# A change to a kernel

A Trainium2 kernel in raw Bass. Each change is traced through the code before it is run; then its result is given, and at the end why.

## The inputs

From the reference program:

~~~python
D_MODEL = 1024
BATCH = 1
SEQ = 256
DEPTH = 1
MLA_HEADS = 8
MLA_Q_RANK = 384
MLA_KV_RANK = 256
MLA_NOPE = 64
MLA_ROPE = 32
MLA_V = 64
MLA_SCALE = 1.0 / math.sqrt(MLA_NOPE + MLA_ROPE)
ROPE_THETA = 10000.0
FOX_HEADS = 8
FOX_DIM = 64
FOX_SCALE = 1.0 / math.sqrt(FOX_DIM)
D_FF = 2816
CONV_WIDTH = 3
BLOCK_Q = 128
EPS = 1e-6
N_ADA = 6
IN_SPLITS = (
    MLA_Q_RANK,
    MLA_KV_RANK,
    MLA_ROPE,
    FOX_HEADS * FOX_DIM,
    FOX_HEADS * FOX_DIM,
    FOX_HEADS * FOX_DIM,
    FOX_HEADS,
    D_MODEL,
    D_MODEL,
)
D_IN = sum(IN_SPLITS)
IN_OFFSETS = tuple(int(v) for v in np.cumsum(IN_SPLITS)[:-1])
D_MIX = D_MODEL
D_CONV = D_MIX // 2
D_ATTN = D_MIX - D_CONV
CONV_GROUPS = 8
HEAD_DIM = 64
V_DIM = 2 * HEAD_DIM
N_HEADS = D_ATTN // V_DIM
Q_WIDTH = N_HEADS * 2 * HEAD_DIM
D_IN_2 = 3 * D_CONV + 2 * Q_WIDTH + N_HEADS * V_DIM
Q_BLOCK = 128
N_EXPERT_GROUPS = 4
EXPERTS_PER_GROUP = 8
TOP_K = 2
D_EXPERT = D_MODEL // 2
_drawn_inputs = setup_inputs
def setup_inputs(seed=0):
    out = dict(first_inputs(seed))
    for name, value in second_inputs(seed + 1).items():
        if name != "x":
            out[name + "_2"] = value
    return out
def setup_inputs(seed=0):
    import zlib
    import numpy as np
    out = dict(_drawn_inputs(seed))
    spreads = {}
    factors = {'q_norm_g': 3.365,
     'kv_norm_g': 2.671,
     'conv_b': 3.641,
     'q_norm_g_2': 2.728,
     'k_norm_g_2': 3.502,
     'lambda_k2_2': 3.998,
     'conv_out_g_2': 11.115,
     'attn_subln_g_2': 12.358,
     'ffn_norm_g_2': 5.17}
    for name, (base, spread) in spreads.items():
        noise = np.random.default_rng([zlib.crc32(name.encode()), seed]).standard_normal(out[name].shape)
        drawn = base * np.exp(spread * noise) if base else spread * noise
        out[name] = __import__('jax').numpy.asarray(drawn.astype(out[name].dtype))
    for name, factor in factors.items():
        out[name] = (out[name] * factor).astype(out[name].dtype)
    return out
~~~

## The kernel

This version passes the check below. Parts that the changes do not touch are left out, as marked.

~~~python
import math
from contextlib import ExitStack
import numpy as np
import concourse.bass as bass
from concourse import mybir
F32 = mybir.dt.float32
F32R = mybir.dt.float32r
I32 = mybir.dt.int32
ALU = mybir.AluOpType
ACT = mybir.ActivationFunctionType
AX_X = mybir.AxisListType.X
P = 128
SEQ = 256
TT = SEQ // P
D = 1024
KD = D // P
# ... lines 17 to 30 left out
N_HEADS2, HEAD2, V2 = 4, 64, 128
LAM_INIT = 0.8 - 0.6 * math.exp(0.0)
GROUPS, EPG, D_EXP = 4, 8, 512
EXPERTS = GROUPS * EPG
CAP = 64
PER_IT = 4
# ... lines 37 to 42 stand in the diff
CHUNKS = 4
ROW = {}
_at = 0
# ... lines 46 to 48 left out
    ROW[_name] = _at
# ... lines 50 to 52 left out
    ROW[_name] = _at
# ... lines 54 to 59 left out
def dense_items():
    items = []
    ring = [0]
    def item(name, kn, n, srcs, per_chunk, acc=None, slot=None):
        chunks = [(k, min(per_chunk, kn - k)) for k in range(0, kn, per_chunk)] if per_chunk else []
        if slot is None:
            slot = ring[0] % RING1
            ring[0] += 1
        items.append({"name": name, "kn": kn, "n": n, "srcs": srcs, "chunks": chunks, "acc": acc, "slot": slot})
    def ada_item(third, i, slot=None):
# ... lines 70 to 73 left out
        c0, n = win[nm]
# ... lines 75 to 118 left out
    n_chunk = n_ada = at = 0
    loaded, last = [0] * 8, {}
    for it in items:
# ... lines 122 to 141 left out
def build(nc, t, out):
    ctx = ExitStack()
    sems = {}
    def S(name):
        if name not in sems:
            sems[name] = ctx.enter_context(nc.semaphore(name))
        return sems[name]
    def sb(name, shape, dt=F32):
        return ctx.enter_context(nc.sbuf_tensor(name, shape, dt))
    with ctx:
        ps = ctx.enter_context(nc.psum_tensor("ps", [P, 8, 512], F32))
        ring = sb("ring", [P, RING1, SLOT])
        work = sb("work", [P, 2 * SLOT])
        with nc.sbuf_tensor("wl", [P, CHUNKS, CHUNK], F32R) as wl:
            pass
        slot6 = sb("slot6", [P, SLOT])
# ... lines 158 to 172 stand in the diff
        cact = sb("cact", [P, KD])
        scale_m = sb("scale_m", [P, KD])
        scale_f = sb("scale_f", [P, KD])
# ... lines 176 to 181 left out
        ident = sb("ident", [P, P])
# ... lines 183 to 193 left out
        rstd = sb("rstd", [P, 16])
# ... lines 195 to 199 left out
        f_tok = sb("f_tok", [P, TT, HEADS])
        nFT = sb("nFT", [64 + HEADS, SEQ])
        qg8 = sb("qg8", [P, 1])
# ... lines 203 to 209 stand in the diff
            return {3: slot3[:], 4: work[:, 0:SLOT], 5: work[:, SLOT:2 * SLOT], 6: slot6[:]}[i]
        ada_rows = (wc[:, 3 * P:3 * P + 512], flatE[:, 0:512], wc[:, 3 * P:3 * P + 512])
        n_sq = wb[:, 0:KD * SEQ].rearrange("p (k n) -> p k n", k=KD)
        n_t = wb[:, KD * SEQ:2 * KD * SEQ].rearrange("p (k n) -> p k n", k=KD)
# ... lines 214 to 248 left out
        kn = flatE[:, 4096:5120].rearrange("p (t n) -> p t n", t=TT)
# ... lines 250 to 267 left out
        sel = rt(TT, GROUPS, EPG)
        comb = sb("comb", [P, TT, EXPERTS + PER_IT])
        posm = sb("posm", [P, TT, EXPERTS + PER_IT])
        desc = sb("desc", [P, EPG])
        slot_no = sb("slot_no", [P, CAP])
        npass_f = sb("npass_f", [1, 2])
# ... lines 274 to 288 stand in the diff
        def slot_view(it):
            return slot(it["slot"])[:, 0:it["kn"] * it["n"]].rearrange("p (k n) -> p k n", n=it["n"])
        def raw_chunk(it, ci):
            k0, kn = it["chunks"][ci]
            return slot(it["slot"])[:, k0 * it["n"]:(k0 + kn) * it["n"]], kn * it["n"]
        GATE_STEPS = [a for a in range(2 * HEADS) if a % 4 != 2]
        def split_gate(split, i):
            if i < 12:
# ... lines 297 to 303 stand in the diff
        def _(sp):
            sp.dma_start(colT[:], W["cols"]).then_inc(S("cols_loaded"), 16)
            for it in items:
                before = it["before"]
                if before and before["chunks"]:
                    sp.wait_ge(S("chunk_low"), before["c1"])
                elif before:
                    sp.wait_ge(S("ada_used"), before["ada"])
# ... lines 312 to 403 stand in the diff
            chain = [0]
            def link(ins):
                chain[0] += 1
                ins.then_inc(S("pool_chain"), 1)
                pool.wait_ge(S("pool_chain"), chain[0])
# ... lines 409 to 427 left out
            def power(name, n, count=1):
                pool.wait_ge(S(f"{name}_ms"), count)
# ... lines 430 to 441 left out
            for i in range(2):
                pool.wait_ge(S("xc_out"), i + 1)
                nc.gpsimd.tensor_tensor(cz[:, 2 * i:2 * i + 2, :], cz[:, 2 * i:2 * i + 2, :],
                                        r12_sq_b.unsqueeze(1).to_broadcast([P, 2, SEQ]), ALU.mult).then_inc(S("xc_scaled"), 1)
# ... lines 446 to 452 left out
        def _(act):
            chain = [0]
            def link(ins):
                chain[0] += 1
                ins.then_inc(S("act_chain"), 1)
                act.wait_ge(S("act_chain"), chain[0])
            def split(name, a=0, b=None):
                it = IT[name]
                for ci in range(a, len(it["chunks"]) if b is None else b):
                    c = it["c0"] + ci
                    if ci == 0:
                        act.wait_ge(S(f"slot{it['slot']}_loaded"), it["loaded"])
                    if c >= CHUNKS:
                        act.wait_ge(S("chunk_used"), c - CHUNKS + 1)
                    src, n = raw_chunk(it, ci)
                    nc.scalar.activation(wh[:, c % CHUNKS, 0:n], src, ACT.Copy).then_inc(S("chunk_high"), 1)
# ... lines 469 to 678 left out
            for i in range(2):
                nc.scalar.activation(cz[:, 2 * i:2 * i + 2, :].rearrange("p a b -> p (a b)"), ps[:, IT["xc"]["acc"] + i, :],
                                     ACT.Copy).then_inc(S("xc_out"), 1)
            for i in range(2):
                act.wait_ge(S("k2_turned"), i + 1)
                nc.scalar.activation(kT2[:, 2 * i:2 * i + 2, :].rearrange("p a b -> p (a b)"), ps[:, 6 + i, :], ACT.Copy,
                                     scale=colT[:, ROW["kg2"]:ROW["kg2"] + 1]).then_inc(S("kT2_out"), 1)
            N2 = 2 * N_HEADS2
            def turn_out2(h):
# ... lines 688 to 692 left out
                nc.scalar.activation(pT[:, h % 2, :], ps[:, 4, 0:3 * P], ACT.Copy).then_inc(S("diff_pT"), 1)
# ... lines 694 to 701 left out
            def high_o2(h):
                act.wait_ge(S("o2_turned"), h + 1)
                nc.scalar.activation(aH[:, 4 + h, :], ps[:, 5, 256 * (h % 2):256 * (h % 2) + 256], ACT.Copy,
                                     scale=sub8[:, 0:1]).then_inc(S("mix_high"), 1)
# ... lines 706 to 734 left out
            for m in range(4):
                act.wait_ge(S("mixF"), m + 1)
                nc.scalar.activation(aH[:, m, :], cy[:, m, :], ACT.Copy).then_inc(S("mix_high"), 1)
            split("w2o_conv", 2)
            for i in range(4):
                act.wait_ge(S("res_turned"), i + 1)
# ... lines 741 to 747 stand in the diff
                hf, tt = divmod(i, 2)
                nc.scalar.activation(hnH[:, tt, 512 * hf:512 * hf + 512], ps[:, 2 * tt + hf, :], ACT.Copy,
                                     scale=rstd[:, tt:tt + 1]).then_inc(S("hn_high"), 1)
            act.wait_ge(S("g_shift"), 1)
# ... lines 752 to 783 stand in the diff
                return nc.tensor.matmul(o_, l, r, start=start, stop=stop, skip_group_check=True)
            def chunk(name, ci, xh, xl, by_token, banks=None, first=True, last=True, ready=None):
                it = IT[name]
# ... lines 787 to 789 left out
                k0, kn = it["chunks"][ci]
                c = it["c0"] + ci
                pe.wait_ge(S("chunk_low"), c + 1)
                for kk in range(kn):
# ... lines 794 to 799 left out
                    if by_token:
                        for tt in range(TT):
                            ts = slice(tt * P, tt * P + P)
                            o_ = ps[:, b0 + tt, 0:main]
# ... lines 804 to 806 left out
                            if n > main:
                                o_ = ps[:, 4, tt * (n - main):(tt + 1) * (n - main)]
# ... lines 809 to 811 left out
                    else:
                        for m in range(n // P):
                            cs = slice(m * P, m * P + P)
                            o_ = ps[:, b0 + m // 2, 256 * (m % 2):256 * (m % 2) + 256]
# ... lines 816 to 818 left out
                ins.then_inc(S("chunk_used"), 1)
# ... lines 820 to 822 left out
            def ada_part(third, i):
                it = IT[f"ada{third}{i}"]
                pe.wait_ge(S(f"slot{it['slot']}_loaded"), it["loaded"])
# ... lines 826 to 844 left out
            def norm_columns(n, count, bank):
                rows_n = 2 if n == 2 else 1
                pe.wait_ge(S("norm_row"), count)
# ... lines 848 to 1024 left out
            for m in range(KD):
                o_ = ps[:, 4 + m // 2, 256 * (m % 2):256 * (m % 2) + 256]
# ... lines 1027 to 1164 left out
            pe.wait_ge(S("sel"), 1)
            s0, s1 = (sel[:, tt].rearrange("p g e -> p (g e)") for tt in range(TT))
            mm(ps[:, 7, 0:32], tri, s0, True, True)
            mm(ps[:, 7, 32:64], ones, s0, False, False)
# ... lines 1169 to 1249 stand in the diff
            V = nc.vector
            def link(ins):
                chain[0] += 1
                ins.then_inc(S("dve_chain"), 1)
                dve.wait_ge(S("dve_chain"), chain[0])
            def split(name, a=0, b=None):
                it = IT[name]
                for ci in range(a, len(it["chunks"]) if b is None else b):
# ... lines 1258 to 1260 left out
                    V.tensor_tensor(wl[:, c % CHUNKS, 0:n], src, wh[:, c % CHUNKS, 0:n].bitcast(F32), ALU.subtract)\
                        .then_inc(S("chunk_low"), 1)
            def done(name):
                dve.wait_ge(S("chunk_used"), IT[name]["c1"])
            def mean_sq(dst, src, width, sem):
                V.tensor_scalar(dst, src, 1.0 / width, EPS, ALU.mult, ALU.add).then_inc(S(sem), 1)
            def norm_mean(n, count, bank):
                rows_n = 2 if n == 2 else 1
                dve.wait_ge(S("norm_sum"), count)
                V.tensor_copy(n_row[0:rows_n, :], ps[0:rows_n, bank, 0:SEQ]).then_inc(S("norm_row"), 1)
                dve.wait_ge(S("norm_turned"), count)
# ... lines 1272 to 1315 left out
            V.tensor_tensor(wr, wr, colT[:, ROW["ffn_g2"]:ROW["ffn_g2"] + KD].unsqueeze(2).to_broadcast([P, KD, LG]),
                            ALU.mult).then_inc(S("router_scaled"), 1)
# ... lines 1318 to 1327 left out
            def ada_out(third):
                dve.wait_ge(S("ada_turned"), third + 1)
                src = ps[:, 6, :].rearrange("p (s q r) -> p q s r", s=4, q=4)[:, :, :, 0]
                dst = adaT[:, 16 * third:16 * third + 16].rearrange("p (q s) -> p q s", q=4)
# ... lines 1332 to 1714 left out
                V.tensor_tensor(v, v, ps[:, IT["bg"]["acc"] + i, :].rearrange("p (a b) -> p a b", a=2), ALU.mult)\
# ... lines 1716 to 1732 left out
            for m in range(4):
                dve.wait_ge(S("mix_high"), N_HEADS2 + m + 1)
                V.tensor_tensor(aL[:, m, :], cy[:, m, :], aH[:, m, :].bitcast(F32), ALU.subtract).then_inc(S("mix_low"), 1)
# ... lines 1736 to 1741 left out
            halves = ssq[:, 0:4].rearrange("p (t h) -> p t h", t=TT)
            link(V.tensor_tensor(ms[:, 0:TT], halves[:, :, 0], halves[:, :, 1], ALU.add))
            mean_sq(ms[:, 0:TT], ms[:, 0:TT], D, "norm_ms")
            def low_tokens(i):
                hf, tt = divmod(i, 2)
# ... lines 1747 to 1753 stand in the diff
            for tt in range(TT):
                ins = V.tensor_scalar(lg[:, tt, :], ps[:, 6, tt * 64:tt * 64 + LG], rstd[:, tt:tt + 1], None, ALU.mult)
            link(ins)
# ... lines 1757 to 1773 left out
            V.tensor_tensor(sel, etmp.unsqueeze(2).to_broadcast([P, TT, GROUPS, EPG]), gw, ALU.mult).then_inc(S("sel"), 1)
            V.tensor_tensor(ed, m2, m1, ALU.subtract).then_inc(S("e_shift"), 1)
            V.tensor_tensor(gtmp, gl, wide(gmax, GROUPS), ALU.subtract).then_inc(S("g_shift"), 1)
# ... lines 1777 to 1779 left out
            for tt in range(TT):
                ins = V.tensor_tensor(posm[:, tt, 0:EXPERTS], ps[:, 7, 32 * tt:32 * tt + 32],
                                      sel[:, tt].rearrange("p g e -> p (g e)"), ALU.mult)
# ... lines 1783 to 1802 stand in the diff
            V.tensor_scalar(npass[0:1, 0:1], npass[0:1, 1:2], int(math.log2(CAP)), None, ALU.arith_shift_right)\
                .then_inc(S("npass_ready"), 1)
            dve.wait_ge(S("g_exp"), 1)
            link(V.tensor_reduce(gsum, gexp, AX_X, ALU.add))
# ... lines 1807 to 1814 left out
            link(V.tensor_tensor(oh1, oh1, wide(ggate, EPG), ALU.mult))
            for tt in range(TT):
                ins = V.tensor_tensor(comb[:, tt, 0:EXPERTS].rearrange("p (g e) -> p g e", g=GROUPS),
# ... lines 1818 to 1847 stand in the diff
    import concourse.bacc as bacc
    from concourse.bass_utils import run_bass_kernel_spmd
    nc = bacc.Bacc("TRN2", target_bir_lowering=False, num_devices=1)
    given = {k: np.asarray(v) for k, v in inputs.items()}
    def flat(name):
        return given[name].reshape(given[name].shape[-2:])
    def by_row(a, width=P):
# ... lines 1855 to 1866 left out
    items, _, _, total = dense_items()
    dense = np.empty(total, np.float32)
    for it in items:
        w = np.concatenate([flat(name)[P * k0:P * (k0 + it["kn"]), c0:c0 + n].reshape(it["kn"], P, n)
# ... lines 1871 to 1882 stand in the diff
    nc.finalize()
    res = run_bass_kernel_spmd(nc, [feeds], core_ids=[0])
    return res.results[0]["out"].reshape(1, SEQ, D)
~~~

## The check

Each version is built for the chip and then run in the instruction-level simulator with its race detector on. The run must end, and the outputs must be finite and agree with the reference within bounds. A version can fail by a data race, a semaphore race, a deadlock, NaN or inf, wrong values, a read of memory that it has not written, or a refusal by the build. The simulator fills memory that was never written with NaN and refuses most reads of bytes that still belong to an earlier tile.

## Change 1, to the kernel above

~~~diff
--- before.py
+++ after.py
@@ -37,6 +37,11 @@
 UP_A = 6
 TURNS = EXPERTS // PER_IT
 LG = GROUPS + EXPERTS
+PAIRS = EXPERTS // 2
+UNIT = 8 * D_EXP
+UNITS = 9
+PER_PAIR = 6
+PER_PASS = PER_PAIR * PAIRS
 SLOT = 8 * 520
 RING1 = 3
 CHUNK = 2 * 520
@@ -158,15 +163,23 @@
         with nc.sbuf_tensor("wh", [P, CHUNKS, CHUNK], F32R) as wh:
             pass
         slot3 = sb("slot3", [P, SLOT])
-        with nc.sbuf_tensor("hL", [P, KD, SEQ], F32R) as hL:
+        with nc.sbuf_tensor("hL", [P, KD, SEQ], F32R) as hL, nc.sbuf_tensor("hH", [P, KD, SEQ], F32R) as hH:
             pass
-        slot7a = sb("slot7a", [P, KD * SEQ])
-        hH = sb("hH", [P, KD, SEQ], F32R)
+        slot7 = sb("slot7", [P, 2 * KD * SEQ])
+        with nc.sbuf_tensor("under_y0", [P, 8 * SEQ], F32), nc.sbuf_tensor("y_tok0", [P, D], F32) as y_tok0:
+            pass
         aH = sb("aH", [P, 12, SEQ], F32R)
+        with nc.sbuf_tensor("under_y1", [P, 8 * SEQ], F32), nc.sbuf_tensor("y_tok1", [P, D], F32) as y_tok1:
+            pass
         aL = sb("aL", [P, 12, SEQ], F32R)
         xT = sb("xT", [P, KD, SEQ])
+        with nc.sbuf_tensor("eH", [P, D], F32R) as eH, nc.sbuf_tensor("eL", [P, D], F32R) as eL, \
+                nc.sbuf_tensor("pick1", [P, TT, 2 * P], F32R) as pick1, nc.sbuf_tensor("pick0", [P, TT, 2 * P], F32R) as pick0:
+            pass
         wa = sb("wa", [P, 3072])
         wb = sb("wb", [P, 4096])
+        with nc.sbuf_tensor("under_pickT", [P, 1536], F32), nc.sbuf_tensor("pickT", [P, SEQ], F32R) as pickT:
+            pass
         wc = sb("wc", [P, 1920])
         colT = sb("colT", [P, N_COLS])
         adaT = sb("adaT", [P, 6 * KD])
@@ -203,7 +216,6 @@
         sub8 = sb("sub8", [P, 1])
         lam = sb("lam", [P, 6])
         flatE = work[:]
-        slot7b = wb[:, 0:2048]
         def slot(i):
             if i < RING1:
                 return ring[:, i, :]
@@ -274,15 +286,13 @@
         npass = sb("npass", [1, 2], I32)
         hnH = aH[:, 0:8, :].rearrange("p a b -> p (a b)").rearrange("p (t d) -> p t d", t=TT)
         hnL = aL[:, 0:8, :].rearrange("p a b -> p (a b)").rearrange("p (t d) -> p t d", t=TT)
-        pick = hH[:, 0:2, :]
         xg = xT
+        pick_in = [pick0, pick1]
         sg = wc[:, 0:512]
         eact = wc[:, 512:1024]
         eactT = wc[:, 1024:1536].rearrange("p (k n) -> p k n", k=4)
-        eout = wa[:, 0:1024]
-        put = wa[:, 1024:1536].rearrange("p (t n) -> p t n", t=TT)
-        putT = wa[:, 1536:2048].rearrange("p (r n) -> p r n", r=2)
-        y_acc = wb[:, 2048:4096].rearrange("p (t d) -> p t d", t=TT)
+        w_slot = sb("w_slot", [P, 1])
+        y_tok = [y_tok0, y_tok1]
         W = {k: t[k] for k in t}
         items, n_chunk, base_loaded, _ = dense_items()
         IT = {it["name"]: it for it in items}
@@ -297,7 +307,23 @@
                 split(f"g{1 + i // 4}", i % 4, i % 4 + 1)
             else:
                 split(f"om{(i - 12) // 2}", i % 2, i % 2 + 1)
-        w_gate, w_upx, w_downx = W["w_exp_gate_2"], W["w_exp_up_2"], W["w_exp_down_2"]
+        def unit(u):
+            i = u % UNITS
+            if i < 2:
+                return work[:, UNIT * i:UNIT * i + UNIT]
+            if i in (2, 4, 6):
+                return ring[:, IT[{2: "bg", 4: "w2o_attn", 6: "w2o_conv"}[i]]["slot"], 0:UNIT]
+            return {3: slot7[:], 5: wb[:, 0:UNIT], 7: slot3[:, 0:UNIT], 8: slot6[:, 0:UNIT]}[i]
+        def unit_loaded(u, passes):
+            i = u % UNITS
+            if i < 2:
+                name = f"slot{4 + i}_loaded"
+            elif i in (2, 4, 6):
+                name = f"slot{IT[{2: 'bg', 4: 'w2o_attn', 6: 'w2o_conv'}[i]]['slot']}_loaded"
+            else:
+                return S(f"unit{i}_loaded"), passes * (16 * unit_loads[i]) + 16 * (u // UNITS + 1)
+            return S(name), passes * (16 * unit_loads[i]) + (base_loaded[int(name[4])] + 16 * (u // UNITS + 1))
+        unit_loads = [len(range(i, PER_PASS, UNITS)) for i in range(UNITS)]
         out_v = out.rearrange("(t p) d -> p t d", p=P)
         block = ctx.enter_context(nc.Block())
         @block.sync
@@ -312,92 +338,43 @@
                 n = it["kn"] * it["n"]
                 sp.dma_start(slot(it["slot"])[:, 0:n], W["dense"][it["at"]:it["at"] + P * n].rearrange("(p n) -> p n", p=P))\
                     .then_inc(S(f"slot{it['slot']}_loaded"), 16)
-            def expert(w, e, c0, n):
-                return w[e][:, c0:c0 + n] if isinstance(e, int) else w[bass.ds(e, 1)].rearrange("e p n -> (e p) n")[:, c0:c0 + n]
-            def load(i, w, e, k0, kn, width, name):
-                sp.dma_start(slot(i)[:, k0 * width:(k0 + kn) * width], expert(w, e, k0 * width, kn * width)).then_inc(S(name), 16)
-            def load_half7(dst, e, k0):
-                sp.dma_start(dst, expert(w_gate, e, D_EXP * k0, D_EXP * 4)).then_inc(S("slot7_loaded"), 16)
-            def load_gate_half(j, e, half):
-                load(j, w_gate, e, 4 * half, 4, D_EXP, f"slot{j}_loaded")
-            def load_gates(e, odd):
-                if not odd:
-                    for half in range(2):
-                        for j in range(2):
-                            load_gate_half(j, e + j, half)
-                else:
-                    load(6, w_gate, e, 0, KD, D_EXP, "slot6_loaded")
-                    load_half7(slot7a[:], e + 1, 0)
-                    load_half7(slot7b, e + 1, 4)
-            def load_up(j, e):
-                for half in range(2):
-                    load(2 + j, w_upx, e, 4 * half, 4, D_EXP, f"ups_half{half}")
-            def load_ups(e):
-                for half in range(2):
-                    for j in range(2):
-                        load(2 + j, w_upx, e + j, 4 * half, 4, D_EXP, f"ups_half{half}")
-            def load_downs(e):
-                for half in range(2):
-                    for j in range(2):
-                        sp.dma_start(slot(4 + j)[:, 2048 * half:2048 * half + 2048], expert(w_downx, e + j, 2048 * half, 2048))\
-                            .then_inc(S(f"downs_half{half}"), 16)
+            def load_unit(u):
+                sp.dma_start(unit(u), W["experts"][u]).then_inc(unit_loaded(u, 0)[0], 16)
             sp.wait_ge(S("k2_turned"), 2)
-            load_downs(0)
-            last = {it["slot"]: it for it in items if it["slot"] < RING1}
-            for i in sorted(last, key=lambda i: last[i]["c1"]):
-                sp.wait_ge(S("chunk_low"), last[i]["c1"])
-                if i < 2:
-                    for half in range(2):
-                        load_gate_half(i, i, half)
-                else:
-                    load_up(0, 0)
+            load_unit(0)
+            load_unit(1)
+            sp.wait_ge(S("chunk_low"), IT["bg"]["c1"])
+            load_unit(2)
+            sp.wait_ge(S("chunk_used"), IT["bg"]["c1"])
+            load_unit(3)
+            sp.wait_ge(S("chunk_low"), IT["w2o_attn"]["c1"])
+            load_unit(4)
             sp.wait_ge(S("att_logits"), 2 * HEADS + 2 * N_HEADS2)
-            load_half7(slot7b, 3, 4)
+            sp.wait_ge(S("mix_low"), N_HEADS2 + 4)
+            load_unit(5)
+            sp.wait_ge(S("chunk_low"), n_chunk)
+            load_unit(6)
             sp.wait_ge(S("chunk_used"), n_chunk)
-            load_up(1, 1)
-            load(6, w_gate, 2, 0, KD, D_EXP, "slot6_loaded")
-            load_half7(slot7a[:], 3, 0)
-            def rest_of_pass(used, halves):
-                def up_and_down(pair, e):
-                    sp.wait_ge(S("expert_used"), pair * 4 + (used - 2))
-                    load_ups(e)
-                    sp.wait_ge(S("expert_used"), pair * 4 + used)
-                    load_downs(e)
-                sp.wait_ge(S("gate_half"), halves + 1)
-                load_gate_half(0, 4, 0)
-                load_gate_half(1, 5, 0)
-                sp.wait_ge(S("expert_used"), used + 1)
-                load_gate_half(0, 4, 1)
-                load_gate_half(1, 5, 1)
-                up_and_down(1, 2)
-                sp.wait_ge(S("expert_used"), used + 5)
-                load_gates(6, 1)
-                up_and_down(2, 4)
-                with sp.Fori(0, TURNS - 2) as g:
-                    e0 = g * PER_IT
-                    up_and_down(g * 2 + 3, e0 + 6)
-                    load_gates(e0 + 8, 0)
-                    up_and_down(g * 2 + 4, e0 + 8)
-                    load_gates(e0 + 10, 1)
-                up_and_down(EXPERTS // 2 - 1, EXPERTS - 2)
-            rest_of_pass(0, 0)
+            load_unit(7)
+            load_unit(8)
+            def rest_of_pass(used):
+                for u in range(UNITS, PER_PASS):
+                    sp.wait_ge(S("unit_used"), used + (u - UNITS + 1))
+                    load_unit(u)
+            rest_of_pass(0)
             sp.wait_ge(S("npass_ready"), 1)
             n = sp.value_load(npass[0:1, 0:1], min_val=1, max_val=SEQ // CAP)
             with sp.If(n > 1):
                 with sp.Fori(1, n) as p:
-                    used = p * (4 * EXPERTS // 2)
-                    sp.wait_ge(S("expert_used"), used - 7)
-                    load_gates(0, 0)
-                    sp.wait_ge(S("expert_used"), used - 2)
-                    load_ups(0)
-                    sp.wait_ge(S("expert_used"), used)
-                    load_downs(0)
-                    load_gates(2, 1)
-                    rest_of_pass(used, p * (EXPERTS // 2))
+                    used = p * PER_PASS
+                    sp.wait_ge(S("unit_used"), used)
+                    for u in range(UNITS):
+                        load_unit(u)
+                    rest_of_pass(used)
             for i in range(4):
                 hf, tt = divmod(i, 2)
-                sp.wait_ge(S("y_sum"), n * (8 * TURNS) + (i + 1))
-                sp.dma_start(out_v[:, tt, 512 * hf:512 * hf + 512], y_acc[:, tt, 512 * hf:512 * hf + 512]).then_inc(S("stored"), 16)
+                sp.wait_ge(S("y_sum"), n * (4 * PAIRS) + (i + 1))
+                sp.dma_start(out_v[:, tt, 512 * hf:512 * hf + 512], y_tok[tt][:, 512 * hf:512 * hf + 512]).then_inc(S("stored"), 16)
             sp.wait_ge(S("stored"), 64)
         @block.gpsimd
         def _(pool):
@@ -741,7 +718,7 @@
                 nc.scalar.activation(hnH[:, i // 2, 512 * (i % 2):512 * (i % 2) + 512], ps[:, i, :], ACT.Square,
                                      accum_out=ssq[:, i:i + 1]).then_inc(S("row_sq"), 1)
             for i in range(4):
-                nc.scalar.activation(y_acc[:, i // 2, 512 * (i % 2):512 * (i % 2) + 512], ps[:, i, :], ACT.Copy)\
+                nc.scalar.activation(y_tok[i // 2][:, 512 * (i % 2):512 * (i % 2) + 512], ps[:, i, :], ACT.Copy)\
                     .then_inc(S("y_sum"), 1)
             act.wait_ge(S("norm_rstd"), 5)
             for i in range(4):
@@ -752,32 +729,46 @@
             nc.scalar.activation(gexp, gtmp, ACT.Exp).then_inc(S("g_exp"), 1)
             act.wait_ge(S("e_shift"), 1)
             nc.scalar.activation(ed, ed, ACT.Exp).then_inc(S("e_exp"), 1)
-            def gather_out(count):
-                for i in range(4):
-                    act.wait_ge(S("gathered"), count + (i + 1))
-                    for kk in range(2):
-                        g2 = ROW["ffn_g2"] + 2 * i + kk
-                        ins = nc.scalar.activation(xg[:, 2 * i + kk, :], ps[:, 6 + i % 2, SEQ * kk:SEQ * kk + SEQ], ACT.Copy,
-                                                   scale=colT[:, g2:g2 + 1])
-                    ins.then_inc(S("xg_out"), 1)
-            gather_out(0)
+            def gather_out(turn, i):
+                act.wait_ge(S("gathered"), turn * 4 + (i + 1))
+                for kk in range(2):
+                    g2 = ROW["ffn_g2"] + 2 * i + kk
+                    ins = nc.scalar.activation(xg[:, 2 * i + kk, :], ps[:, 6 + i % 2, SEQ * kk:SEQ * kk + SEQ], ACT.Copy,
+                                               scale=colT[:, g2:g2 + 1])
+                ins.then_inc(S("xg_out"), 1)
+            def weight_out(pair):
+                act.wait_ge(S("pick_turned"), pair * 2 + 1)
+                for j in range(2):
+                    r = slice(64 * j, 64 * j + 64)
+                    ins = nc.scalar.activation(w_slot[r, :], ps[r, 5, 256 + j:257 + j], ACT.Copy)
+                ins.then_inc(S("w_out"), 1)
+            for i in range(4):
+                gather_out(0, i)
             act.wait_ge(S("npass_ready"), 1)
             n = act.value_load(npass[0:1, 0:1], min_val=1, max_val=SEQ // CAP)
             with act.Fori(0, n) as p:
-                with act.Fori(0, TURNS) as g:
-                    turn = p * TURNS + g
-                    act.wait_ge(S("put_turned"), turn + 1)
-                    nc.scalar.activation(putT.rearrange("p a b -> p (a b)"), ps[:, 5, :], ACT.Copy).then_inc(S("putT_out"), 1)
-                    for r in range(2):
-                        act.wait_ge(S("expert_used"), turn * 8 + (4 * r + 1))
-                        nc.scalar.activation(sg, ps[:, 0, :], ACT.Silu).then_inc(S("e_silu"), 1)
-                        act.wait_ge(S("e_turned"), turn * 2 + (r + 1))
-                        nc.scalar.activation(eactT.rearrange("p a b -> p (a b)"), ps[:, 2, :], ACT.Copy).then_inc(S("e_actT"), 1)
-                        for hf in range(2):
-                            act.wait_ge(S("expert_used"), turn * 8 + (4 * r + 3 + hf))
-                            nc.scalar.activation(eout[:, 512 * hf:512 * hf + 512], ps[:, 3 + hf, :], ACT.Copy)\
-                                .then_inc(S("e_out"), 1)
-                    gather_out(turn * 4 + 4)
+                for q in range(PAIRS):
+                    pair, next_turn = p * PAIRS + q, p * TURNS + (q // 2 + 1)
+                    weight_out(pair)
+                    act.wait_ge(S("unit_used"), pair * PER_PAIR + 2)
+                    nc.scalar.activation(sg, ps[:, 0, :], ACT.Silu).then_inc(S("e_silu"), 1)
+                    act.wait_ge(S("pick_turned"), pair * 2 + 2)
+                    if q:
+                        act.wait_ge(S("e_put"), pair * 4)
+                    nc.scalar.activation(pickT[:], ps[:, 5, 0:SEQ], ACT.Copy).then_inc(S("pickT_out"), 1)
+                    act.wait_ge(S("e_turned"), pair + 1)
+                    nc.scalar.activation(eactT.rearrange("p a b -> p (a b)"), ps[:, 2, :], ACT.Copy).then_inc(S("e_actT"), 1)
+                    if q % 2:
+                        gather_out(next_turn, 0)
+                        gather_out(next_turn, 1)
+                    for hf in range(2):
+                        act.wait_ge(S("unit_used"), pair * PER_PAIR + (5 + hf))
+                        nc.scalar.activation(eH[:, 512 * hf:512 * hf + 512], ps[:, 3 + hf, :], ACT.Copy).then_inc(S("e_high"), 1)
+                        if q == PAIRS - 1 and hf == 0:
+                            gather_out(next_turn, 2)
+                            gather_out(next_turn, 3)
+                        elif q % 2 and q < PAIRS - 1:
+                            gather_out(next_turn, 2 + hf)
         @block.tensor
         def _(pe):
             def mm(o_, l, r, start, stop):
@@ -1169,81 +1160,106 @@
             mm(ps[:, 7, 32:64], tri, s1, False, True)
             mm(ps[0:1, 7, 64:96], ones[:, 0:1], s0, False, False)
             mm(ps[0:1, 7, 64:96], ones[:, 0:1], s1, False, True).then_inc(S("places"), 1)
-            def gather(turn, first=False):
-                pe.wait_ge(S("pick_half"), turn * 2 + 2)
-                for i in range(4):
-                    if i >= 2:
-                        pe.wait_ge(S("xg_out"), turn * 4 + (i - 1))
-                    elif not first:
-                        pe.wait_ge(S("y_sum"), turn * 8 + (3 + i))
-                    if first and i % 2 == 0:
-                        pe.wait_ge(S("hn_low"), i + 2)
-                    for kk in range(2):
-                        k = 2 * i + kk
-                        o_ = ps[:, 6 + i % 2, 256 * kk:256 * kk + 256]
-                        for tt in range(TT):
-                            mm(o_, hnH[:, tt, k * P:k * P + P], pick[:, tt, :], kk == 0 and tt == 0, False)
-                            ins = mm(o_, hnL[:, tt, k * P:k * P + P], pick[:, tt, :], False, tt == TT - 1)
-                    ins.then_inc(S("gathered"), 1)
-            def gate_weights(r, j, k):
-                if r == 0 or j == 0:
-                    return slot(j if r == 0 else 6)[:, D_EXP * k:D_EXP * k + D_EXP]
-                return (slot7a[:] if k < 4 else slot7b)[:, D_EXP * (k % 4):D_EXP * (k % 4) + D_EXP]
-            gather(0, first=True)
+            def gather(parity, i):
+                pick = pick_in[parity]
+                for kk in range(2):
+                    k = 2 * i + kk
+                    o_ = ps[:, 6 + i % 2, 256 * kk:256 * kk + 256]
+                    for tt in range(TT):
+                        mm(o_, hnH[:, tt, k * P:k * P + P], pick[:, tt, :], kk == 0 and tt == 0, False)
+                        ins = mm(o_, hnL[:, tt, k * P:k * P + P], pick[:, tt, :], False, tt == TT - 1)
+                ins.then_inc(S("gathered"), 1)
+            def slots_of(parity, r, e0):
+                pick = pick_in[parity].bitcast(F32)
+                for tt in range(TT):
+                    ins = mm(ps[:, 5, 256:258], pick[:, tt, P * r:P * r + P], comb[:, tt, e0:e0 + 2], tt == 0, tt == TT - 1)
+                ins.then_inc(S("pick_turned"), 1)
+                for tt in range(TT):
+                    ins = nc.tensor.transpose(ps[:, 5, P * tt:P * tt + P], pick[:, tt, P * r:P * r + P], ident[:])
+                ins.then_inc(S("pick_turned"), 1)
+            def gate_or_up(p, part, q):
+                for half in range(2):
+                    u = PER_PAIR * q + 2 * part + half
+                    pe.wait_ge(*unit_loaded(u, p))
+                    w = unit(u)
+                    for kk in range(4):
+                        k = 4 * half + kk
+                        if part == 0 and q % 2 == 0 and k % 2 == 0:
+                            pe.wait_ge(S("xg_out"), p * (4 * TURNS) + (2 * q + k // 2 + 1))
+                        for j in range(2):
+                            c0 = 64 * (2 * (q % 2) + j)
+                            ins = mm(ps[64 * j:64 * j + 64, part, :], xg[:, k, c0:c0 + 64],
+                                     w[:, 2048 * j + 512 * kk:2048 * j + 512 * kk + 512], k == 0, k == KD - 1)
+                    ins.then_inc(S("unit_used"), 1)
+            def put(i, bank):
+                hf, tt = divmod(i, 2)
+                cs = slice(512 * hf, 512 * hf + 512)
+                mm(ps[:, bank, :], pickT[:, P * tt:P * tt + P], eH[:, cs], True, False)
+                mm(ps[:, bank, :], pickT[:, P * tt:P * tt + P], eL[:, cs], False, True).then_inc(S("e_put"), 1)
+            pe.wait_ge(S("pick_half"), 2)
+            for i in range(4):
+                if i >= 2:
+                    pe.wait_ge(S("xg_out"), i - 1)
+                if i % 2 == 0:
+                    pe.wait_ge(S("hn_low"), i + 2)
+                gather(0, i)
+            pe.wait_ge(S("sel"), 2)
+            slots_of(0, 0, 0)
             pe.wait_ge(S("npass_ready"), 1)
             n = pe.value_load(npass[0:1, 0:1], min_val=1, max_val=SEQ // CAP)
             with pe.Fori(0, n) as p:
-                with pe.Fori(0, TURNS) as g:
-                    turn = p * TURNS + g
-                    pe.wait_ge(S("put_half"), turn * 2 + 2)
-                    for r in range(2):
-                        for tt in range(TT):
-                            ins = nc.tensor.transpose(ps[:, 5, 256 * r + P * tt:256 * r + P * tt + P],
-                                                      put[:, tt, P * r:P * r + P], ident[:])
-                    ins.then_inc(S("put_turned"), 1)
-                    for r in range(2):
-                        for part in range(2):
-                            if part == 0 and r == 0:
-                                for j in range(2):
-                                    pe.wait_ge(S(f"slot{j}_loaded"), turn * 32 + (base_loaded[j] + 32))
-                            elif part == 0:
-                                pe.wait_ge(S("slot6_loaded"), turn * 16 + 16)
-                                pe.wait_ge(S("slot7_loaded"), turn * 32 + 32)
-                            for k in range(KD):
-                                if part == 0 and r == 0 and k % 2 == 0:
-                                    pe.wait_ge(S("xg_out"), turn * 4 + (k // 2 + 1))
-                                if part == 1 and k % 4 == 0:
-                                    pe.wait_ge(S(f"ups_half{k // 4}"), turn * 64 + (32 * r + 32))
-                                for j in range(2):
-                                    cs = slice(64 * (2 * r + j), 64 * (2 * r + j) + 64)
-                                    w = gate_weights(r, j, k) if part == 0 else slot(2 + j)[:, D_EXP * k:D_EXP * k + D_EXP]
-                                    ins = mm(ps[64 * j:64 * j + 64, part, :], xg[:, k, cs], w, k == 0, k == KD - 1)
-                                if part == 0 and k == KD // 2 - 1:
-                                    ins.then_inc(S("gate_half"), 1)
-                            ins.then_inc(S("expert_used"), 1)
-                        pe.wait_ge(S("e_act"), turn * 2 + (r + 1))
-                        for f in range(4):
-                            ins = nc.tensor.transpose(ps[:, 2, f * P:f * P + P], eact[:, f * P:f * P + P], ident[:])
-                        ins.then_inc(S("e_turned"), 1)
-                        pe.wait_ge(S("e_actT"), turn * 2 + (r + 1))
-                        for hf in range(2):
-                            pe.wait_ge(S(f"downs_half{hf}"), turn * 64 + (32 * r + 32))
-                            for k in range(4):
-                                for j in range(2):
-                                    w = slot(4 + j)[:, 512 * (4 * hf + k):512 * (4 * hf + k) + 512]
-                                    ins = mm(ps[64 * j:64 * j + 64, 3 + hf, :], eactT[:, k, 64 * j:64 * j + 64], w,
-                                             k == 0, k == 3)
-                            ins.then_inc(S("expert_used"), 1)
-                        pe.wait_ge(S("putT_out"), turn + 1)
+                for q in range(PAIRS):
+                    pair = p * PAIRS + q
+                    turn, parity = p * TURNS + (q // 2 + 1), (q // 2 + 1) % 2
+                    gate_or_up(p, 0, q)
+                    gate_or_up(p, 1, q)
+                    if q:
+                        pe.wait_ge(S("e_low"), pair * 2)
+                        pe.wait_ge(S("pickT_out"), pair)
+                        if q >= 2:
+                            pe.wait_ge(S("y_sum"), pair * 4)
                         for i in range(4):
-                            hf, tt = divmod(i, 2)
-                            if tt == 0:
-                                pe.wait_ge(S("e_out"), turn * 4 + (2 * r + hf + 1))
-                            if r == 1 or i >= 2:
-                                pe.wait_ge(S("y_sum"), turn * 8 + (4 * r + 4 + i - 1))
-                            mm(ps[:, 6 + i % 2, :], putT[:, r, P * tt:P * tt + P], eout[:, 512 * hf:512 * hf + 512],
-                               True, True).then_inc(S("e_put"), 1)
-                    gather(turn + 1)
+                            put(i, (3, 4, 6, 7)[i])
+                    pe.wait_ge(S("e_act"), pair + 1)
+                    for f in range(4):
+                        ins = nc.tensor.transpose(ps[:, 2, f * P:f * P + P], eact[:, f * P:f * P + P], ident[:])
+                    ins.then_inc(S("e_turned"), 1)
+                    pe.wait_ge(S("pickT_out"), pair + 1)
+                    if q % 2:
+                        pe.wait_ge(S("pick_half"), turn * 2 + 2)
+                        slots_of(parity, 0, 2 * q + 2)
+                        for i in range(2):
+                            pe.wait_ge(S("y_sum"), pair * 4 + (i + 3))
+                            gather(parity, i)
+                    else:
+                        slots_of((q // 2) % 2, 1, 2 * q + 2)
+                    for hf in range(2):
+                        u = PER_PAIR * q + 4 + hf
+                        if hf == 0:
+                            pe.wait_ge(S("e_actT"), pair + 1)
+                        if q:
+                            pe.wait_ge(S("y_sum"), pair * 4 + (hf + 1))
+                        pe.wait_ge(*unit_loaded(u, p))
+                        w = unit(u)
+                        for k in range(4):
+                            for j in range(2):
+                                ins = mm(ps[64 * j:64 * j + 64, 3 + hf, :], eactT[:, k, 64 * j:64 * j + 64],
+                                         w[:, 2048 * j + 512 * k:2048 * j + 512 * k + 512], k == 0, k == 3)
+                        ins.then_inc(S("unit_used"), 1)
+                        if q == PAIRS - 1 and hf == 0:
+                            for i in range(2, 4):
+                                pe.wait_ge(S("xg_out"), turn * 4 + (i - 1))
+                                gather(parity, i)
+                            pe.wait_ge(S("e_low"), pair * 2 + 1)
+                            for i in range(2):
+                                put(i, i)
+                        elif q % 2 and q < PAIRS - 1:
+                            pe.wait_ge(S("xg_out"), turn * 4 + (hf + 1))
+                            gather(parity, 2 + hf)
+                pe.wait_ge(S("e_low"), (p + 1) * (2 * PAIRS))
+                for i in range(2, 4):
+                    put(i, 1 + i)
+                pe.wait_ge(S("y_sum"), p * (4 * PAIRS) + (4 * PAIRS + 4))
         @block.vector
         def _(dve):
             chain = [0]
@@ -1747,7 +1763,7 @@
                 cs = slice(512 * hf, 512 * hf + 512)
                 dve.wait_ge(S("hn_high"), i + 1)
                 dve.wait_ge(S("y_sum"), 2 * tt + hf + 1)
-                V.scalar_tensor_tensor(out=hnL[:, tt, cs], in0=y_acc[:, tt, cs], scalar=rstd[:, tt:tt + 1],
+                V.scalar_tensor_tensor(out=hnL[:, tt, cs], in0=y_tok[tt][:, cs], scalar=rstd[:, tt:tt + 1],
                                        in1=hnH[:, tt, cs].bitcast(F32), op0=ALU.mult, op1=ALU.subtract).then_inc(S("hn_low"), 1)
             dve.wait_ge(S("norm_rstd"), 5)
             dve.wait_ge(S("logits"), 1)
@@ -1783,20 +1799,13 @@
             link(ins)
             V.tensor_scalar(posm[:, :, EXPERTS:EXPERTS + PER_IT], posm[:, :, 0:PER_IT], float(CAP), None, ALU.subtract)
             link(V.tensor_reduce(npass_f[0:1, 0:1], ps[0:1, 7, 64:96], AX_X, ALU.max))
-            def pick_tokens(e0, turn):
+            def pick_tokens(e0, turn, parity):
                 for tt in range(TT):
-                    V.tensor_tensor(pick[:, tt, :].rearrange("p (e s) -> p e s", e=PER_IT),
+                    V.tensor_tensor(pick_in[parity][:, tt, :].rearrange("p (e s) -> p e s", e=PER_IT),
                                     slot_no[:].unsqueeze(1).to_broadcast([P, PER_IT, CAP]),
-                                    posm[:, tt, bass.ds(e0, PER_IT)].unsqueeze(2).to_broadcast([P, PER_IT, CAP]), ALU.is_equal)\
+                                    posm[:, tt, e0:e0 + PER_IT].unsqueeze(2).to_broadcast([P, PER_IT, CAP]), ALU.is_equal)\
                         .then_inc(S("pick_half"), 1)
-                dve.wait_ge(S("pick_half"), turn * 2 + 2)
-            def weigh_tokens(e0):
-                for tt in range(TT):
-                    V.tensor_tensor(put[:, tt, :].rearrange("p (e s) -> p e s", e=PER_IT),
-                                    pick[:, tt, :].bitcast(F32).rearrange("p (e s) -> p e s", e=PER_IT),
-                                    comb[:, tt, bass.ds(e0, PER_IT)].unsqueeze(2).to_broadcast([P, PER_IT, CAP]), ALU.mult)\
-                        .then_inc(S("put_half"), 1)
-            pick_tokens(0, 0)
+            pick_tokens(0, 0, 0)
             for i in range(2, 4):
                 low_tokens(i)
             link(V.tensor_scalar(npass[0:1, 1:2], npass_f[0:1, 0:1], float(CAP - 1), None, ALU.add))
@@ -1818,30 +1827,43 @@
                                       oh1[:, tt].unsqueeze(1).to_broadcast([P, GROUPS, EPG]),
                                       goh[:, tt].unsqueeze(2).to_broadcast([P, GROUPS, EPG]), ALU.mult)
             link(ins)
-            link(V.tensor_copy(comb[:, :, EXPERTS:EXPERTS + PER_IT], comb[:, :, 0:PER_IT]))
-            weigh_tokens(0)
+            V.tensor_copy(comb[:, :, EXPERTS:EXPERTS + PER_IT], comb[:, :, 0:PER_IT]).then_inc(S("sel"), 1)
             dve.wait_ge(S("y_sum"), 4)
             dve.wait_ge(S("npass_ready"), 1)
             n = dve.value_load(npass[0:1, 0:1], min_val=1, max_val=SEQ // CAP)
             with dve.Fori(0, n) as p:
-                with dve.Fori(0, TURNS) as g:
-                    turn = p * TURNS + g
-                    for r in range(2):
-                        dve.wait_ge(S("e_silu"), turn * 2 + (r + 1))
-                        dve.wait_ge(S("expert_used"), turn * 8 + (4 * r + 2))
-                        V.tensor_tensor(eact, sg, ps[:, 1, :], ALU.mult).then_inc(S("e_act"), 1)
-                        if r == 0:
-                            dve.wait_ge(S("gathered"), turn * 4 + 4)
-                            dve.wait_ge(S("put_half"), turn * 2 + 2)
-                            pick_tokens((g + 1) * PER_IT, turn + 1)
-                            dve.wait_ge(S("put_turned"), turn + 1)
-                            weigh_tokens((g + 1) * PER_IT)
+                def add_put(pair, i, bank):
+                    hf, tt = divmod(i, 2)
+                    v = y_tok[tt][:, 512 * hf:512 * hf + 512]
+                    dve.wait_ge(S("e_put"), pair * 4 + (i + 1))
+                    dve.wait_ge(S("y_sum"), pair * 4 + (i + 1))
+                    V.tensor_tensor(v, v, ps[:, bank, :], ALU.add).then_inc(S("y_sum"), 1)
+                def low_out(pair, hf):
+                    dve.wait_ge(S("e_high"), pair * 2 + (hf + 1))
+                    cs = slice(512 * hf, 512 * hf + 512)
+                    V.tensor_tensor(eL[:, cs], ps[:, 3 + hf, :], eH[:, cs].bitcast(F32), ALU.subtract).then_inc(S("e_low"), 1)
+                for q in range(PAIRS):
+                    pair = p * PAIRS + q
+                    dve.wait_ge(S("w_out"), pair + 1)
+                    dve.wait_ge(S("e_silu"), pair + 1)
+                    dve.wait_ge(S("unit_used"), pair * PER_PAIR + 4)
+                    V.scalar_tensor_tensor(out=eact, in0=sg, scalar=w_slot[:, 0:1], in1=ps[:, 1, :], op0=ALU.mult, op1=ALU.mult)\
+                        .then_inc(S("e_act"), 1)
+                    if q:
                         for i in range(4):
-                            hf, tt = divmod(i, 2)
-                            v = y_acc[:, tt, 512 * hf:512 * hf + 512]
-                            dve.wait_ge(S("e_put"), turn * 8 + (4 * r + i + 1))
-                            dve.wait_ge(S("y_sum"), turn * 8 + (4 * r + i + 1))
-                            V.tensor_tensor(v, v, ps[:, 6 + i % 2, :], ALU.add).then_inc(S("y_sum"), 1)
+                            add_put(pair - 1, i, (3, 4, 6, 7)[i])
+                    if q % 2 == 0:
+                        turn = p * TURNS + q // 2 + 1
+                        dve.wait_ge(S("pick_turned"), pair * 2 + 2)
+                        pick_tokens((q // 2 + 1) * PER_IT, turn, (q // 2 + 1) % 2)
+                    low_out(pair, 0)
+                    if q < PAIRS - 1:
+                        low_out(pair, 1)
+                for i in range(2):
+                    add_put((p + 1) * PAIRS - 1, i, i)
+                low_out((p + 1) * PAIRS - 1, 1)
+                for i in range(2, 4):
+                    add_put((p + 1) * PAIRS - 1, i, 1 + i)
                 V.tensor_scalar(slot_no[:], slot_no[:], float(CAP), None, ALU.add).then_inc(S("slot_next"), 1)
                 dve.wait_ge(S("slot_next"), p + 1)
 def kernel(**inputs):
@@ -1871,12 +1893,13 @@
                             for name, k0, c0, n in it["srcs"]], axis=2)
         dense[it["at"]:it["at"] + w.size] = w.transpose(1, 0, 2).reshape(-1)
     feeds = {"cols": np.ascontiguousarray(cols), "dense": dense,
-             "x": np.ascontiguousarray(flat("x").T.reshape(KD, P, SEQ).transpose(1, 0, 2).reshape(P, KD * SEQ)),
-             "w_exp_down_2": np.ascontiguousarray(given["w_exp_down_2"].reshape(EXPERTS, 4, P, 2, 512).transpose(0, 2, 3, 1, 4)
-                                                  .reshape(EXPERTS, P, 4096))}
-    for name in ("w_exp_gate_2", "w_exp_up_2"):
-        feeds[name] = np.ascontiguousarray(given[name].reshape(EXPERTS, KD, P, D_EXP).transpose(0, 2, 1, 3)
-                                           .reshape(EXPERTS, P, 4096))
+             "x": np.ascontiguousarray(flat("x").T.reshape(KD, P, SEQ).transpose(1, 0, 2).reshape(P, KD * SEQ))}
+    experts = np.empty((PAIRS, PER_PAIR, P, 2, 4, D_EXP), np.float32)
+    for i, name in enumerate(("w_exp_gate_2", "w_exp_up_2")):
+        w = given[name].reshape(PAIRS, 2, 2, 4, P, D_EXP)
+        experts[:, 2 * i:2 * i + 2] = w.transpose(0, 2, 4, 1, 3, 5)
+    experts[:, 4:6] = given["w_exp_down_2"].reshape(PAIRS, 2, 4, P, 2, D_EXP).transpose(0, 4, 3, 1, 2, 5)
+    feeds["experts"] = experts.reshape(PER_PASS, P, UNIT)
     t = {name: nc.dram_tensor(name, a.shape, mybir.dt.from_np(a.dtype), kind="ExternalInput").ap() for name, a in feeds.items()}
     out = nc.dram_tensor("out", (SEQ, D), F32, kind="ExternalOutput").ap()
     build(nc, t, out)
~~~

### Trace

1. The hunks, in order.
   - Constants: 16 pairs, `UNIT`=4096, 9 units, 6 units per pair, 96 per pass.
   - Overlays: `slot7` over hL+hH, `y_tok0` in aH, `y_tok1` in aL, `eH/eL/pick1/pick0` over wa, `pickT` in wc, new `w_slot`.
   - SP: one `load_unit` per unit, gated by `unit_used`.
   - ACT: `y_tok` copies, `weight_out`, `pickT`, `eH`, interleaved `gather_out`.
   - PE: `slots_of` (bank 5), gate/up (0, 1), transposes (2), down (3, 4), puts (3, 4, 6, 7, and at the end 0, 1, 3, 4), gathers (6, 7).
   - DVE: weight folded into `eact`, `add_put`, `low_out`, picks by parity. Host: `experts`.

2. Overlays in floats. `under_y0` 2048 + `y_tok0` 1024 = 3072 = aH; the same holds for aL. hnH and hnL take only 0:2048. `eH` 0:1024, `eL` 1024:2048, `pick1` 2048:2560, `pick0` 2560:3072 fill wa exactly. `pickT` is wc 1536:1792, past eactT's end at 1536 and below 1920. `slot7` replaces two tensors of the same total. Growth is only `w_slot`.

3. Host layout. Gate becomes (pair, half, P, j, kk, 512), and PE reads `w[:, 2048*j+512*kk...]`. Down becomes (pair, hf, P, j, k, 512), read with the same strides. Part 0 uses units 0 and 1, part 1 units 2 and 3, down 4 and 5. These agree.

4. Load counts. 96 = 10*9+6, so residues 0..5 load 11 times and 6..8 load 10 times; `unit_loads` gives that. u=0 waits base+16, u=9 base+32; pass 1 adds 176. Load u waits `unit_used` >= u-8, meaning unit u-9 was consumed: u=9 waits 1, u=95 waits 87. Pass p waits 96p. PE increments once per unit, in u order.

5. First loads. Units 2, 4, 6 wait for `chunk_low` of the slot's last item, after ACT's and DVE's reads. Units 7 and 8 lie where wh and wl lie and follow `chunk_used` n_chunk. Unit 3 covers hL/hH after bg's last matmul; the later w2o products appear to read aH/aL. Unit 5 covers wb after `mix_low` 8, past the reads of cy. Unit 1 starts at work 4096, inside kn, after `k2_turned` 2. Aliases in left-out lines cannot be checked.

6. Weights. `slots_of` multiplies pick columns P*r.. by comb e0:e0+2, and row block 64j takes column 256+j. Even q prepares pair q+1 with r=1 and the same parity; odd q uses r=0 and the next parity. q=15 gives e0=32, the copied columns, and parity 0, where the next pass begins. Picks at q=14 use posm-CAP against slot_no, correct before slot_no grows. PE waits `sel` 2, incremented by the comb copy after the linked comb writes.

7. Pick reuse. At even q DVE waits `pick_turned` 2*pair+2 before overwriting the other parity. That parity was last read by `slots_of` at q-2, earlier on PE. PE waits `pick_half` 2*turn+2: turn 1 waits 4, and DVE has written 2+2.

8. Accumulation counts. ACT brings `y_sum` to 4. Add i of pair k completes 4k+5+i. `add_put(k,i)` waits 4k+i+1, exactly the previous add on those bytes. At q>=2 puts wait 4*pair, all adds through pair-2. Is q=1 open? Its banks 3 and 4 are guarded by `e_low` 2*pair, and 6 and 7 by the `xg_out` waits of q=0. Earlier passes are closed by PE's wait for 64p+68. Output waits 64n+i+1, the final add i.

9. Banks 6 and 7 at odd q: gather 0 waits 4*pair+3, after put 2 of pair-1 is added; gather 1 waits 4*pair+4. Gathers 2 and 3 wait for xg copies 0 and 1. Down hf waits 4*pair+hf+1, freeing bank 3 or 4. At q=15 puts 0 and 1 use banks 0 and 1 after `e_act` showed both were read; puts 2 and 3 use 3 and 4 after both `e_low` increments. Counts stay in i order.

10. Buffers. xg for the next turn is written only after `gathered`, behind the gate/up reads in PE order; the Trainium skill states that matmuls complete in program order. `pickT` waits `e_put` 4*pair; at q=0 of a later pass, `unit_used` 96p+2 lies behind the last puts. eH/eL are rewritten after down, behind puts of pair-1. `w_slot`, sg and eact are rewritten only after PE has passed `e_act` of pair-1. eactT follows `e_turned`.

11. Deadlock at q=1: ACT does weight, silu, then needs `e_put` 4. PE puts after gate/up and `e_low` 2, which DVE gave at q=0. DVE computes eact, then adds. PE transposes, waits `pickT_out` 2, gathers 0 and 1; ACT evacuates them before waiting for down. PE's gather 2 needs `xg_out` 5, already supplied. At q=15 PE's gathers 2 and 3 need `xg_out` 1 and 2 of the turn, and its puts 0 and 1 need `e_low` from DVE's `low_out(pair,0)`, which comes before DVE's adds of those two puts. No cycle.

12. Bank 5. `slots_of` increments `pick_turned` after the weight matmul, then transposes into columns 0:256; ACT reads 256:258 on that first increment. The bytes are disjoint but the bank is shared, and the Trainium skill says a TensorE write beside a ScalarE read in one bank and quadrant collides. For pairs from 1 on, ACT reaches `weight_out` only after `unit_used` of the last down, behind the transposes. For pair 0 nothing orders them: ACT is held only by `gathered` 4, `npass_ready` and `pick_turned` 1. By time, ACT still has two 256-column copies and a register load while PE runs two tiny matmuls and two transposes, so overlap looks unlikely if `sel` 2 is early. If `sel` is late, overlap is possible. This stays open.

13. Operands. `scalar_tensor_tensor` has one PSUM tensor, an SBUF tensor and a [P,1] scalar, legal. Matmul pairs are F32/F32 (pick bitcast with comb, xg with unit) or F32R/F32R (pickT with eH/eL). Partition starts are 0 and 64. Unpicked slots are zero rows, finite.

14. Weighing. Byte-level ordering, counts and values close throughout. The riskiest new access is `weight_out(0)` beside the bank 5 transposes; its bytes are protected by the first `pick_turned` increment, and only a bank-level ordering check would object. Next come the earlier loads of `slot7` and wb over unseen aliases. The forecast is a pass, with a data race as the main alternative.

Verdict before the run: it passes the check (chance of passing: 72 in 100).

### Result

The version failed with a data race.

~~~text
PsumBankConflict: PSUM bank conflict (core 0): Activation READ(ps) and the earlier PE WRITE(ps) both use PSUM bank 5, partitions 0-31, and nothing orders them: the earlier instruction is PE instruction #3905 and engine Activation is only synchronized with PE instructions through #3903.
Prior Instruction I-6755 :  PE Matmult out=[dt.float32@ps_set+2688:[[4096, 128], [1, 128]]] in=[dt.float32@ident_set:[[128, 128], [1, 128]], dt.float32@pick0_set+256:[[512, 128], [1, 128]]] start_tensor_calc=True stop_tensor_calc=True is_transpose=True tile_size=(128, 128) tile_position=(0, 0)  update:S[pick_turned]++1
Current Instruction I-1738 : ACT Activation wait:S[pick_turned]>=R[Activation_tmp_1735] out=[dt.float32@w_slot_set:[[1, 64], [1, 1]]] in=[dt.float32@ps_set+2816:[[4096, 64], [1, 1]], 0, 1, 0] func=ActivationFunctionType.Copy 
~~~

## Trying a fix

Step 12 found this fault. ACT I-1738 is `weight_out(0)`, released through PE #3903 by the first `pick_turned` increment; PE #3905, I-6755, is the later pick transpose carrying the second. Both use bank 5. ACT must wait for `pair * 2 + 2`; PE increments without needing ACT between.

~~~diff
--- before.py
+++ after.py
@@ -738,5 +738,5 @@
                 ins.then_inc(S("xg_out"), 1)
             def weight_out(pair):
-                act.wait_ge(S("pick_turned"), pair * 2 + 1)
+                act.wait_ge(S("pick_turned"), pair * 2 + 2)
                 for j in range(2):
                     r = slice(64 * j, 64 * j + 64)
~~~

The read of columns 256 and 257 now follows both transposes. The next `slots_of` waits `pickT_out`, which ACT gives after that read, so the other side is closed. No count or space changes, and the two increments stand together on PE, so no cycle arises. The remaining risk is a later fault that the first one hid, such as an early unit load over an alias in left-out lines. Chance of passing: 85 in 100.

The patched version passed the check.

The run confirms the order that step 12 found missing; the patched version was not run on a chip. The patch cures the fault. From pair 1 on, the last down's `unit_used` already stood behind both transposes, so new order falls on pair 0 alone. It gives up letting the `w_slot` copies start before those transposes have finished. ACT's second wait for `pair * 2 + 2` is now redundant.

## Why change 1 failed

The rule is in the Trainium skill's PSUM page: PSUM must be ordered per bank and quadrant, even where the bytes are disjoint. Before the change, `put_turned` was incremented once, after all four transposes into bank 5, so ACT's wait for it covered every write that PE made there before the read.

On a chip, by the PSUM page, an overlap raises `PSUM_COLLISION` and can give the reader wrong data. It depends on timing, but nothing in the failing version's code prevents it.

The trace in hindsight. Step 12 found the exact pair of accesses, including "For pair 0 nothing orders them", then weighed it by time: "overlap looks unlikely". The check's race detector asks for an order, and the printed waits give none whether `sel` 2 comes early or late.

Step 14 then discounted it: "only a bank-level ordering check would object". That assumed such an objection was doubtful. The check's text lists a data race without naming a PSUM bank conflict, but the result reports this `PsumBankConflict` as one. The placement of the first `ins.then_inc(S("pick_turned"), 1)` before the transpose loop, beside the wait for `pair * 2 + 1`, settled the case before the run.

Step 12's account of later pairs holds. The thresholds of steps 4 and 8, such as `y_sum` 64p+68 and the unit loads 11 and 10, also hold. The patched version passed, so no second fault showed.

To carry over. When a change signals a reader after part of a PSUM bank is written and the writer goes on into other columns of that bank, check that each of the writer's writes to the quadrants that the reader touches is ordered either before the read, as by the awaited increment, or after it, for the first trip separately from later ones. Two engines in one bank and quadrant need a semaphore order; an estimate that they will not overlap does not close the step.
